# A change to a kernel

A Trainium2 kernel in raw Bass. Each change is traced through the code before it is run; then its result is given, and at the end why.

## The inputs

From the reference program:

~~~python
D_MODEL = 2048
BATCH = 1
SEQ = 256
DEPTH = 2
N_MIXERS = 2
GRID_W = 64
NORM_EPS = 1e-6
MLSTM_HEADS = 4
MLSTM_V_DIM = D_MODEL // MLSTM_HEADS
MLSTM_QK_DIM = MLSTM_V_DIM // 2
MLSTM_CHUNK = 128
MLSTM_F_BIAS_LO = 3.0
MLSTM_F_BIAS_HI = 6.0
MLSTM_IN = 2 * MLSTM_HEADS * MLSTM_QK_DIM + 2 * MLSTM_HEADS * MLSTM_V_DIM + 4 * MLSTM_HEADS
ATTN_HEAD_DIM = 128
ATTN_Q_HEADS = D_MODEL // ATTN_HEAD_DIM
ATTN_KV_HEADS = 4
ATTN_GROUPS = ATTN_Q_HEADS // ATTN_KV_HEADS
ATTN_Q_BLOCK = 128
ROPE_THETA = 10000.0
ATTN_IN = (ATTN_Q_HEADS + 2 * ATTN_KV_HEADS) * ATTN_HEAD_DIM
PEER_HEADS = 8
PEER_N_KEYS = 128
PEER_EXPERTS = PEER_N_KEYS ** 2
PEER_TOPK = 16
PEER_QUERY_DIM = 256
PEER_HALF = PEER_QUERY_DIM // 2
PEER_TOKEN_BLOCK = 128
PEER_V_SCALE = PEER_HEADS ** -0.5
kernel_name = "hybrid_mlstm_axialgqa_peer_encoder"
_drawn_inputs = setup_inputs
def setup_inputs(seed: int = 0) -> dict:
    key = jax.random.key(seed)
    ks = jax.random.split(key, 17)
    n_a = (DEPTH + N_MIXERS - 1) // N_MIXERS
    n_b = DEPTH // N_MIXERS
    f32 = jnp.float32
    nrm = lambda k, shape, scale: jax.random.normal(k, shape, f32) * scale
    gain = lambda k, shape: 1.0 + 0.05 * jax.random.normal(k, shape, f32)
    nq = ATTN_Q_HEADS * ATTN_HEAD_DIM
    f_bias = jnp.linspace(MLSTM_F_BIAS_LO, MLSTM_F_BIAS_HI, MLSTM_HEADS, dtype=f32)
    base = jnp.array([0.0, 1.0, 0.0, 1.0], f32)[:, None] * f_bias[None, :]
    return {
        'x': nrm(ks[0], (BATCH, SEQ, D_MODEL), 1.0),
        'ln_mix': gain(ks[1], (DEPTH, D_MODEL)),
        'ln_ffn': gain(ks[2], (DEPTH, D_MODEL)),
        'mlstm_w_in': nrm(ks[3], (n_a, D_MODEL, MLSTM_IN), D_MODEL ** -0.5),
        'mlstm_gate_bias': base[None] + nrm(ks[4], (n_a, 4, MLSTM_HEADS), 0.1),
        'mlstm_head_norm': gain(ks[5], (n_a, MLSTM_HEADS, MLSTM_V_DIM)),
        'mlstm_w_out': nrm(ks[6], (n_a, MLSTM_HEADS * MLSTM_V_DIM, D_MODEL), (MLSTM_HEADS * MLSTM_V_DIM) ** -0.5),
        'attn_w_in': nrm(ks[7], (n_b, D_MODEL, ATTN_IN), D_MODEL ** -0.5),
        'attn_q_norm': gain(ks[8], (n_b, ATTN_HEAD_DIM)),
        'attn_k_norm': gain(ks[9], (n_b, ATTN_HEAD_DIM)),
        'attn_w_out': nrm(ks[10], (n_b, nq, D_MODEL), nq ** -0.5),
        'peer_wq': nrm(ks[11], (DEPTH, D_MODEL, PEER_HEADS * PEER_QUERY_DIM), D_MODEL ** -0.5),
        'peer_k1': nrm(ks[12], (DEPTH, PEER_N_KEYS, PEER_HALF), PEER_HALF ** -0.5),
        'peer_k2': nrm(ks[13], (DEPTH, PEER_N_KEYS, PEER_HALF), PEER_HALF ** -0.5),
        'peer_u': nrm(ks[14], (DEPTH, PEER_EXPERTS, D_MODEL), D_MODEL ** -0.5),
        'peer_v': nrm(ks[15], (DEPTH, PEER_EXPERTS, D_MODEL), PEER_V_SCALE),
    }
def setup_inputs(seed=0):
    import zlib
    import numpy as np
    out = dict(_drawn_inputs(seed))
    spreads = {}
    factors = {'attn_q_norm': 4.857, 'attn_k_norm': 4.643}
    for name, (base, spread) in spreads.items():
        noise = np.random.default_rng([zlib.crc32(name.encode()), seed]).standard_normal(out[name].shape)
        drawn = base * np.exp(spread * noise) if base else spread * noise
        out[name] = __import__('jax').numpy.asarray(drawn.astype(out[name].dtype))
    for name, factor in factors.items():
        out[name] = (out[name] * factor).astype(out[name].dtype)
    return out
~~~

## The kernel

This version passes the check below. Parts that the changes do not touch are left out, as marked.

~~~python
import concourse.bass as bass
from concourse import mybir
from contextlib import ExitStack
import numpy as np
F32 = mybir.dt.float32
F32R = mybir.dt.float32r
U32 = mybir.dt.uint32
ALU = mybir.AluOpType
ACT = mybir.ActivationFunctionType
AX = mybir.AxisListType
P = 128
GRID_W = 64
# ... lines 13 to 19 left out
C_SIN = C_COS + 256
C_KEPT = C_SIN + 128
M_TRI, M_ONES, M_MASK = 0, 256, 384
M_SEL = M_MASK + 4 * 256
M_ALL = M_SEL + 8 * 128
C_TRI, C_ONES, C_MASK, C_SEL = (C_KEPT + m for m in (M_TRI, M_ONES, M_MASK, M_SEL))
C_ALL = C_KEPT + M_ALL
# ... lines 27 to 53 left out
class Steps:
    def __init__(self, eng, sem):
        self.eng, self.sem, self.n, self.loop = eng, sem, 0, 0
    def did(self, ins):
        self.n += 1
        ins.then_inc(self.sem, 1)
        return self.loop + self.n
    def need(self, count):
        self.eng.wait_ge(self.sem, count)
def trunk_kernel(nc, consts, x, ln_mix, ln_ffn, m_w_in, m_gate_bias, m_head_norm, m_w_out,
                 a_w_in, a_q_norm, a_k_norm, a_w_out, wq, k1T, k2T, uv_tab, out):
    D = x.shape[-1]
    KT = D // P
    NB = x.shape[1] // P
# ... lines 68 to 74 left out
    HEADS = wq.shape[1]
    TOPK = 16
    CH = 512
    QK = KT // 4
    SLOT = QK * CH
    NUV = NDIAG = 6
    RING = 2 * NUV
    UNITS = NB * HEADS
    assert SLOT == D and NB == 2 and T == 256 and M_V == CH and DH == P
    with ExitStack() as ctx:
        def sb(name, cols, dt=F32, rows=P):
# ... lines 86 to 90 left out
        def parts_in(name, cols, host, at=0):
            return nc.alloc_sbuf_tensor_at(name, [P, cols], F32R, offset=placed[host] + 4 * at)
        def sem(name):
            return ctx.enter_context(nc.semaphore(name))
        const = sb("const", C_KEPT)
        shared = sb("shared", 3072)
# ... lines 97 to 99 left out
        arena = sb("arena", 3 * NB * D)
        gain = sb("gain", D)
        w_gate = sb("w_gate", KT * 16)
        bias = sb("bias", 16)
# ... lines 104 to 107 left out
        tri = [shared[:, M_TRI + d * P:M_TRI + (d + 1) * P] for d in range(2)]
        ones = shared[:, M_ONES:M_ONES + P]
        iota = const[:, C_IOTA:C_IOTA + 16]
        xb = [x_sb[:, b * D:(b + 1) * D] for b in range(NB)]
        ring = [ring_sb[:, s * SLOT:(s + 1) * SLOT] for s in range(RING)]
# ... lines 113 to 119 left out
        gatesT = ring[10][0:16, 0:T]
        xn = [arena[:, b * D:(b + 1) * D] for b in range(NB)]
        yT = arena[:, 2 * D:4 * D].rearrange("p (k t) -> p k t", t=T)
        ssq, ms, rstd = small[:, 0:2], small[:, 8:10], small[:, 16:18]
        ssq4, sq_junk = small[:, 24:32], shared[:, 2560:3072]
        EXPERTS = uv_tab.shape[1]
        uv_rows = uv_tab.rearrange("l e d -> (l e) d")
        banks = [ctx.enter_context(nc.psum_tensor(f"bank{i}", [P, CH], F32)) for i in range(8)]
        acc, trb, mis = banks[0:4], banks[4:6], banks[6:8]
        consts_in, shared_in, gain_in = sem("consts_in"), sem("shared_in"), sem("gain_in")
        x_in = [sem("x_in0"), sem("x_in1")]
        keys_in, wg_in, qkg_in = sem("keys_in"), sem("wg_in"), sem("qkg_in")
        dve_done, act_done = sem("dve_done"), sem("act_done")
        ssq_ready, ms_ready, rstd_ready, xn_ready = sem("ssq_ready"), sem("ms_ready"), sem("rstd_ready"), sem("xn_ready")
        tr_full = [sem("tr_full_act"), sem("tr_full_dve")]
        tr_out = [sem("tr_out_act"), sem("tr_out_dve")]
        tr_hi = sem("tr_hi")
        w_landed = [sem(f"w_landed{j}") for j in range(4)]
        w_hi = sem("w_hi")
        w_lo = [sem(f"w_lo{j}") for j in range(4)]
        w_used = sem("w_used")
# ... lines 141 to 146 stand in the diff
        negm_ready, en_ready, decay_ready = sem("negm_ready"), sem("en_ready"), sem("decay_ready")
        s_full, s_used, p_ready = sem("s_full"), sem("s_used"), sem("p_ready")
        h_full, h_out, msh_ready, rh_ready, h_ready = (sem(n) for n in ("h_full", "h_out", "msh_ready", "rh_ready", "h_ready"))
        sq_ready, msq_ready, rq_ready, qk_ready = (sem(n) for n in ("sq_ready", "msq_ready", "rq_ready", "qk_ready"))
        as_full, amax_ready, ap_ready, an_ready, o_full, o_hi, o_out = (sem(n) for n in ("as_full", "amax_ready", "ap_ready", "an_ready", "o_full", "o_hi", "o_out"))
        wq_landed = [sem("wq_landed0"), sem("wq_landed1")]
        wq0_landed = [sem("wq0_landed0"), sem("wq0_landed1")]
        rq_full, rq_out, sc_full, sc_out = (sem(n) for n in ("rq_full", "rq_out", "sc_full", "sc_out"))
        top_ready, gexp_ready, idx_ready, idx_taken = (sem(n) for n in ("top_ready", "gexp_ready", "idx_ready", "idx_taken"))
        uv_landed = [sem(f"uv_landed{s}") for s in range(NUV)]
        dot_done = sem("dot_done")
        v_used = sem("v_used")
        keys_landed = [sem(f"keys_landed{j}") for j in range(4)]
        bank_done = sem("bank_done")
        tanh_in, tanh_out, w_ready, diag_ready = sem("tanh_in"), sem("tanh_out"), sem("w_ready"), sem("diag_ready")
        x_out, stored = sem("x_out"), sem("stored")
        mproj = arena[:, :].rearrange("p (b n) -> p b n", b=NB)
        m_v = mproj[:, :, 2 * NQK:2 * NQK + NV]
        m_o = mproj[:, :, 2 * NQK + NV:2 * NQK + 2 * NV]
        m_h = mproj[:, :, 0:NV]
        m_qkT = ring_sb[:, 10 * SLOT:12 * SLOT].rearrange("p (k t) -> p k t", t=T)
        def m_D(u):
            return mproj[:, u // 8, (u % 8) * T:(u % 8 + 1) * T]
        m_PT = ring[11].rearrange("p (h s t) -> p h s t", h=M_HEADS, s=NB)
        g_sb, gf, ge, gd, gr, gz, gz2, gp = (sb(f"gate{i}", 32) for i in range(8))
# ... lines 172 to 175 left out
        h_junk = ring[10][:, 0:CH]
        h_bank = [acc[0], acc[1], mis[0], mis[1]]
# ... lines 178 to 180 left out
        a_k = arena[:, 0:1024].rearrange("p (b n) -> p b n", b=NB)
        a_v = arena[:, 1024:2048].rearrange("p (b n) -> p b n", b=NB)
# ... lines 183 to 201 left out
        def tile(cols, dt=F32):
# ... lines 203 to 225 left out
        GR = {}
# ... lines 227 to 240 left out
        def wait_groups(eng, first, n):
            for par in range(2):
                last = max((g for g in range(first, first + n) if g % 2 == par), default=None)
                if last is not None:
                    eng.wait_ge(tr_out[par], last // 2 + 1)
        def copy_group(eng, copy, g, dst, cols=512, rows=P):
            eng.wait_ge(tr_full[g % 2], g // 2 + 1)
            src = trb[g % 2][0:rows, 0:cols]
            if len(dst.shape) == 3:
                src = src.rearrange("p (k t) -> p k t", t=dst.shape[2])
            copy(dst, src).then_inc(tr_out[g % 2], 1)
# ... lines 252 to 260 left out
        def hi_groups(act, copy, name, groups):
            for g in groups:
                at = GR[name] + g
                act.wait_ge(tr_full[at % 2], at // 2 + 1)
                copy(norm_dst(g, actT_hi), trb[at % 2][:, :].rearrange("p (k t) -> p k t", t=P)).then_inc(tr_hi, 1)
        def lo_groups(dve, name, groups):
            for g in groups:
                at = GR[name] + g
                dve.wait_ge(tr_hi, SPLIT[name] + g + 1)
                nc.vector.tensor_tensor(norm_dst(g, actT_lo), trb[at % 2][:, :].rearrange("p (k t) -> p k t", t=P),
                                        norm_dst(g, actT_hi).bitcast(F32), ALU.subtract).then_inc(tr_out[at % 2], 1)
        def w_raw(c, j):
# ... lines 273 to 276 left out
            return ring[2 * j]
        def hi_weights(act, c, quarters):
            for j in quarters:
                if isinstance(c, int) and c == 16:
                    act.wait_ge(v_used, NUV + LAYER_TILES - 3 + j)
                    act.wait_ge(keys_landed[j], 16)
                else:
                    act.wait_ge(w_landed[j], c * 16 + 16)
                if isinstance(c, int) and c == 17 and j < 2:
                    act.wait_ge(w_used, c * 4 + (j + 1))
                nc.scalar.copy(w_hi_of[j], w_raw(c, j)).then_inc(w_hi, 1)
        def lo_weights(dve, c, quarters):
            for j in quarters:
                dve.wait_ge(w_hi, c * 4 + (j + 1))
                nc.vector.tensor_tensor(w_lo_of[j], w_raw(c, j), w_hi_of[j].bitcast(F32), ALU.subtract).then_inc(w_lo[j], 1)
# ... lines 292 to 304 left out
        W_CH = {"m_in": (0, 12), "m_out": (12, 4), "a_in": (16, 6), "a_out": (22, 4)}
        M_CHUNKS = 16
        ALL_CHUNKS = 26
        waits_passed = {"pool": sem("pool_waits_passed"), "dve": sem("dve_waits_passed")}
        def settle(eng):
            eng.sem_inc(waits_passed["pool" if eng is pool_engine[0] else "dve"], 1)
        pool_engine = [None]
        block = ctx.enter_context(nc.Block())
# ... lines 313 to 321 stand in the diff
            def load_chunks(w, first, n, column=0, skip=0):
                with sp.Fori(skip, n) as c:
                    for j in range(4):
                        sp.wait_ge(w_used, c * 4 + (4 * first + j + 1))
                        load_quarter(w, bass.ds(c * CH + column * CH, CH), ring[2 * j], j)
            def load_queries(l):
                keys = [k1T, k2T]
                for i in range(2):
                    if l:
                        sp.wait_ge(sc_out, HEADS + 1)
                    sp.dma_start(keysT[:, i * P:(i + 1) * P], keys[i][l]).then_inc(keys_in, 16)
                rows = wq.rearrange("l h p n -> (l h p) n")
                def load(h, slots=wq_slot, landed=wq_landed):
                    for i in range(2):
                        sp.dma_start(slots[i].rearrange("p k n -> p (k n)"),
                                     rows[bass.ds(h * P + l * HEADS * P, P), i * SLOT:(i + 1) * SLOT]).then_inc(landed[i], 16)
                load(0, wq0_slot, wq0_landed)
                load(1)
# ... lines 340 to 346 stand in the diff
            sp.dma_start(bias[:, :], m_gate_bias[0].rearrange("t h -> (t h)").partition_broadcast(P)).then_inc(wg_in, 16)
            load_chunks(m_w_in[0], *W_CH["m_in"], skip=1)
            load_chunks(m_w_out[0], *W_CH["m_out"])
            sp.wait_ge(h_ready, 8)
            load_queries(0)
            for i, g in enumerate((a_q_norm, a_k_norm)):
                sp.dma_start(qkgain[:, i * P:(i + 1) * P], g[0].partition_broadcast(P)).then_inc(qkg_in, 16)
            sp.wait_ge(rq_full, HEADS + 1)
            sp.wait_ge(v_used, NUV + LAYER_TILES - 2)
            for j in range(4):
                load_quarter(a_w_in[0], slice(4 * CH, 5 * CH), w_raw(16, j), j, keys_landed)
                sp.sem_inc(w_landed[j], 16)
            for j in range(2):
                load_quarter(a_w_in[0], slice(5 * CH, 6 * CH), w_raw(17, j), j)
            for j in range(2, 4):
                sp.wait_ge(w_used, 4 * 17 + j + 1)
                load_quarter(a_w_in[0], slice(5 * CH, 6 * CH), w_raw(17, j), j)
            load_chunks(a_w_in[0], W_CH["a_in"][0] + 2, 4)
            load_chunks(a_w_out[0], *W_CH["a_out"])
            sp.wait_ge(o_full, A_HEADS)
            load_queries(1)
            sp.wait_ge(x_out, 4 * (NB + 1))
            sp.dma_start(out[0, 0:P, :], xb[0]).then_inc(stored, 16)
            for n in range(4):
                sp.wait_ge(x_out, 4 * (NB + 1) + n + 1)
                sp.dma_start(out[0, P:2 * P, n * CH:(n + 1) * CH], xb[1][:, n * CH:(n + 1) * CH]).then_inc(stored, 16)
            sp.wait_ge(stored, 16 * 5)
        @block.gpsimd
        def _(pool):
            pool_engine[0] = pool
            pool.wait_ge(consts_in, 16)
# ... lines 378 to 380 left out
            def norm(s, blocks=range(NB)):
                for b in blocks:
                    pool.wait_ge(ms_ready, 2 * s + b + 1)
                    rsqrt_of(rstd[:, b:b + 1], ms[:, b:b + 1], 1).then_inc(rstd_ready, 1)
            def gathers(l):
                quarters = 4 + 4 * (M_CHUNKS if l == 0 else ALL_CHUNKS)
                for u in range(UNITS):
                    gu, par = l * UNITS + u, u % 2
                    pool.wait_ge(idx_ready, gu + 1)
                    nc.gpsimd.tensor_copy(idx_cur[par][:, :], idx_next[:, :]).then_inc(idx_taken, 1)
                    pool.wait_ge(idx_taken, gu + 1)
                    for k in range(TOPK):
                        if u == 0 and k < 4:
                            pool.wait_ge(w_used, quarters - 3 + k)
                        if l == 0 and u == HEADS + 2 and k == 2:
                            norm(2, [0])
                        if u == 0 and k == FIRST_QUERY_SLOT:
                            norm(2 * l + 1, [1])
# ... lines 399 to 401 left out
                        nc.gpsimd.indirect_dma_start(
                            out=uv_slot[at], out_offset=None, in_=uv_rows,
                            in_offset=bass.IndirectOffsetOnAxis(ap=idx_cur[par][:, k:k + 1], axis=0),
                        ).then_inc(uv_landed[at], 16)
            norm(0)
# ... lines 407 to 409 left out
            norm(1, [0])
            gathers(0)
            norm(2, [1])
# ... lines 413 to 415 left out
            norm(3, [0])
            gathers(1)
        @block.scalar
        def _(act):
            st = Steps(act, act_done)
            copy = nc.scalar.copy
            act.sem_inc(acc_out, 4)
            gains = [ln_mix[0], m_head_norm[0].rearrange("h v -> (h v)"), ln_ffn[0], ln_mix[1], ln_ffn[1]]
            def load_gain(i):
                act.dma_start(gain[:, :], gains[i].partition_broadcast(P)).then_inc(gain_in, 16)
            def square(s, b):
                if s == 0:
# ... lines 428 to 434 stand in the diff
                if n:
                    act.wait_ge(ssq4_ready, n)
                nc.scalar.activation(sq_junk, xb[b][:, c * CH:(c + 1) * CH], ACT.Square,
                                     accum_out=ssq4[:, 4 * b + c:4 * b + c + 1]).then_inc(ssq4_ready, 1)
            def output_chunks(l, first):
                for c in range(3):
                    for b in range(NB):
                        square_part(l, c, b)
                    hi_weights(act, first + c + 1, [3])
                    if c < 2:
                        hi_weights(act, first + c + 2, [0])
                        copy_y(act, copy, l, c, 1)
                        hi_weights(act, first + c + 2, [1, 2])
            def split_ahead(c, quarters=3):
                hi_weights(act, c, [3])
                hi_weights(act, c + 1, range(quarters))
            def project_chunk(dst, pair, par, func=ACT.Copy, split=split_ahead):
                c = pair * 2 + par
                split(c)
                for b in range(NB):
                    if b == 0:
                        act.wait_ge(first_full, c + 1)
# ... lines 457 to 478 stand in the diff
            act.wait_ge(exp_in, 1)
            nc.scalar.activation(ge[:, 0:16], gf[:, 0:16], ACT.Exp, scale=-1.0).then_inc(exp_out, 1)
            project(mproj, 2, 4)
            def split_among_copies(c):
                hi_weights(act, c, [3])
                for q in range(3):
                    if c == 4:
                        copy_group(act, copy, GR["qk"] + 2 * q, qkT_dst(2 * q))
                    hi_weights(act, c + 1, [q])
                    if c == 5 and q == 0:
                        copy_group(act, copy, GR["a"], aT[:, :], cols=T, rows=8)
            assert GR["qk"] % 2 == 0 and GR["a"] % 2 == 0
            project_chunk(mproj, 2, 0, split=split_among_copies)
            copy_group(act, copy, GR["qk"] + 6, qkT_dst(6))
            project_chunk(mproj, 2, 1, split=split_among_copies)
            project_chunk(mproj, 3, 0)
            act.wait_ge(negm_ready, 1)
            nc.scalar.activation(m_en[:, :], m_nm[:, :], ACT.Exp).then_inc(en_ready, 1)
            for i in range(16):
                nc.scalar.activation(m_D(i), m_D(i), ACT.Exp,
                                     bias=m_negM[:, i:i + 1]).then_inc(decay_ready, 1)
            project_chunk(mproj, 3, 1)
            project(mproj, 8, 10, ACT.Sigmoid)
            project_chunk(mproj, 5, 0, ACT.Sigmoid)
# ... lines 503 to 505 left out
            for i in range(8):
# ... lines 507 to 511 left out
                st.did(nc.scalar.activation(h_junk, h_bank[i % 4][:, :], ACT.Square, accum_out=h_ssq[:, i:i + 1]))
# ... lines 513 to 527 left out
            def peer(l):
# ... lines 529 to 534 left out
                def router_scores(h, blocks=slice(0, NB)):
# ... lines 536 to 538 left out
                    act.wait_ge(rstd_ready, 2 * (2 * l + 1) + hi)
                    for b in range(lo, hi):
                        dst = scur[:, :] if (h, hi) == (0, 1) else scores_bh[:, b, h * (2 * P):(h + 1) * (2 * P)]
                        last = nc.scalar.activation(dst, mis[1][:, b * 2 * P:(b + 1) * 2 * P], ACT.Copy,
                                                    scale=rstd[:, b:b + 1])
                    last.then_inc(sc_out, 1)
                def gate_exp(gu):
                    act.wait_ge(top_ready, gu + 1)
                    nc.scalar.activation(g_exp[:, :], c_top[:, :], ACT.Exp, bias=negmax[:, :],
                                         accum_out=g_sum[:, :]).then_inc(gexp_ready, 1)
                def unit(u):
                    gu = l * UNITS + u
                    head = scored_head(u)
                    for k in range(TOPK):
# ... lines 553 to 555 left out
                        if tiles:
                            c = slice(tiles[0], k + 1)
                            act.wait_ge(tanh_in, gu * TOPK + k + 1)
                            nc.scalar.activation(e_th[:, c], e_in[:, c], ACT.Tanh, scale=GELU_C).then_inc(tanh_out, len(tiles))
                            act.wait_ge(w_ready, gu * TOPK + k + 1)
                        for t in tiles:
                            act.wait_ge(v_used, gu * TOPK + (t + 1))
                            nc.scalar.activation(diag[slot_of(gu, t)][:, :], ident, ACT.Copy,
                                                 scale=e_w[:, t:t + 1]).then_inc(diag_ready, 1)
# ... lines 565 to 570 left out
                def results(b):
                    for n in range(4):
# ... lines 573 to 576 left out
                        nc.scalar.copy(xb[b][:, n * CH:(n + 1) * CH], acc[n][:, :]).then_inc(x_out, 1)
# ... lines 578 to 606 left out
            act.wait_ge(xn_ready, 6)
            load_gain(4)
            def square_heads(c, n):
                if n:
                    act.wait_ge(msq_ready, n)
                for b in range(NB):
# ... lines 613 to 616 left out
                    nc.scalar.activation(a_sq[:, b * CH:(b + 1) * CH], acc[2 * (c % 2) + b][:, :],
                                         ACT.Square).then_inc(sq_ready, 1)
# ... lines 619 to 631 left out
            for b in range(NB):
                nc.scalar.copy(a_v[:, b, :], acc[2 + b][:, :]).then_inc(acc_out, 1)
# ... lines 634 to 636 left out
            def exponents(h):
# ... lines 638 to 640 left out
                for b in range(NB):
                    nc.scalar.activation(a_P[h % 2][:, b, :], mis[h % 2][:, b * T:(b + 1) * T], ACT.Exp,
                                         bias=a_nmx[:, 2 * (h % 2) + b:2 * (h % 2) + b + 1],
                                         scale=q_scale(1 + h // 4, b, h % 4),
                                         accum_out=a_sum[:, 2 * (h % 2) + b:2 * (h % 2) + b + 1]).then_inc(ap_ready, 1)
# ... lines 646 to 650 left out
            for c in range(2):
                hi_weights(act, 19 + c, [3])
                hi_weights(act, 20 + c, range(2))
                copy_queries(c)
                hi_weights(act, 20 + c, [2])
                square_heads(19 + c, 2 + c)
            hi_weights(act, 21, [3])
            for h in range(2):
                exponents(h)
            hi_weights(act, 22, range(2))
# ... lines 661 to 663 left out
            hi_weights(act, 22, [2])
# ... lines 665 to 668 left out
            for h in range(2, A_HEADS + 2):
# ... lines 670 to 674 left out
                nc.scalar.copy(actT_hi[:, h - 2, :], acc[(h - 2) % 4][:, 0:T]).then_inc(o_hi, 1)
                if h == 6:
                    hi_weights(act, 22, [3])
                if h == 8:
                    copy_queries(3)
            hi_weights(act, 23, range(3))
            output_chunks(1, 22)
            peer(1)
        @block.tensor
        def _(pe):
            mm, tp = nc.tensor.matmul, nc.tensor.transpose
# ... lines 686 to 694 stand in the diff
                for i in range(4):
# ... lines 696 to 706 stand in the diff
                    if b == 0:
                        pe.wait_ge(w_lo[j], c + 1)
                    for k in range(QK):
                        x_hi, x_lo = (t[:, QK * j + k, b * P:(b + 1) * P] for t in (actT_hi, actT_lo))
                        w_hi_k, w_lo_k = (t[j][:, k * CH:(k + 1) * CH] for t in (w_hi_of, w_lo_of))
                        for i, (xp, wp) in enumerate(((x_hi, w_hi_k), (x_hi, w_lo_k), (x_lo, w_hi_k))):
                            last = mm(acc[2 * par + b][:, :], xp, wp, start=(j == 0 and k == 0 and i == 0),
                                      stop=(j == 3 and k == QK - 1 and i == 2), skip_group_check=True)
                    if b == 1:
                        last.then_inc(w_used, 1)
                    elif j == 3:
                        last.then_inc(first_full, 1)
                def by_quarters(c, par):
                    for j in range(4):
                        for b in range(NB):
                            quarter(c, par, b, j)
                        if after is not None:
                            after(c, j)
                def by_blocks(c):
# ... lines 726 to 738 stand in the diff
                    first += 2
                stop = end - 2 if within is not None else end
                if after is not None:
                    for c in range(first, stop):
                        by_quarters(c, c % 2)
                elif first < stop:
                    with pe.Fori(first // 2, stop // 2) as pair:
                        for par in range(2):
                            by_quarters(pair * 2 + par, par)
                if within is not None:
                    by_quarters(end - 2, 0)
                    by_blocks(end - 1)
            ROUTER_PARTS = [(side, half) for side in range(2) for half in range(2)]
            def router(l, h, parts):
                for side, half in parts:
                    if side == 0:
                        pe.wait_ge(wq_landed[half], h * 16 + l * (HEADS - 1) * 16)
                    for k in range(8 * half, 8 * half + 8):
                        last = mm(mis[0][:, side * T:(side + 1) * T], wq_slot[half][:, k % 8, side * P:(side + 1) * P],
                                  yT[:, k, :], start=(k == 0), stop=(k == KT - 1), skip_group_check=True)
                if parts[-1] == ROUTER_PARTS[-1]:
                    last.then_inc(rq_full, 1)
            def first_router(l, b, chunks):
# ... lines 762 to 764 left out
                for side in range(2):
                    for k in range(4 * chunks[0], 4 * chunks[-1] + 4):
                        last = mm(mis[0][:, side * T + b * P:side * T + (b + 1) * P],
# ... lines 768 to 771 left out
            def y_transposes(l, c, b):
# ... lines 773 to 775 left out
                for i in range(4):
                    f = 4 * c + i
                    last = tp(trb[at % 2][:, i * P:(i + 1) * P], xn[b][:, f * P:(f + 1) * P], ident)
                last.then_inc(tr_full[at % 2], 1)
            def router_scores(l, h, blocks=(0, 1)):
                n = h + (l * (HEADS + 1) + 1) if blocks != (0,) else l * (HEADS + 1)
                pe.wait_ge(rq_out, n + 1)
                for b in blocks:
                    for side in range(2):
                        i = 2 * b + side
                        last = mm(mis[1][:, i * P:(i + 1) * P], q_T[:, (2 * side + b) * P:(2 * side + b + 1) * P],
                                  keysT[:, side * P:(side + 1) * P], start=True, stop=True, skip_group_check=True)
                last.then_inc(sc_full, 1)
            def y_behind(l, first):
                def after(c, j):
                    if c > first and j == 1:
                        for b in range(NB):
                            y_transposes(l, c - first - 1, b)
                return after
            def last_chunk(l):
                def within(b, j):
                    if (b, j) == (0, 1):
                        y_transposes(l, 2, 0)
                    elif (b, j) == (0, 2):
                        first_router(l, 0, (0, 1))
                    elif (b, j) == (0, 3):
                        first_router(l, 0, (2,))
                        y_transposes(l, 3, 0)
                        first_router(l, 0, (3,))
                        pe.wait_ge(keys_in, 32 * (l + 1))
                        router_scores(l, 0, (0,))
# ... lines 807 to 814 stand in the diff
                for i, (wp, xp) in enumerate(parts):
                    last = mm(mis[0][0:16, 0:T], wp[:, k * 16:(k + 1) * 16], xp[:, k, :],
                              start=(k == 0 and i == 0), stop=(k == KT - 1 and i == 2))
            last.then_inc(gT_full, 1)
            pe.wait_ge(gT_ready, 1)
            for b in range(NB):
                last = tp(mis[1][:, b * 16:(b + 1) * 16], gatesT[:, b * P:(b + 1) * P], const[0:16, C_ID:C_ID + 16])
            last.then_inc(gates_full, 1)
            project(2, 4)
            pe.wait_ge(shared_in, 16)
            pe.wait_ge(ls_ready, 1)
            for b in range(NB):
                for d in range(2):
                    o = mis[1][:, b * 8 + d * 4:b * 8 + d * 4 + 4]
# ... lines 829 to 833 left out
            def transposed_qk(groups):
                pe.wait_ge(acc_out, 4 + 8)
                for g in groups:
                    wait_bank(pe, GR["qk"] + g)
                    for i in range(4):
                        tile, b = 2 * g + i // 2, i % 2
                        last = tp(trb[(GR["qk"] + g) % 2][:, i * P:(i + 1) * P], mproj[:, b, tile * P:(tile + 1) * P], ident)
# ... lines 841 to 847 left out
            def broadcast_a(first):
# ... lines 849 to 877 left out
            def heads_between(c, j):
# ... lines 879 to 889 left out
                pe.wait_ge(acc_out, 4 + 22)
# ... lines 891 to 924 left out
            def peer(l):
# ... lines 926 to 929 left out
                def unit(u):
                    gu, end = l * UNITS + u, u % HEADS == HEADS - 1
                    for k in range(TOPK):
# ... lines 933 to 946 left out
                        if gu == UNITS - 1 and 10 <= k < 14:
                            pe.wait_ge(xn_ready, 5)
# ... lines 949 to 989 left out
            def a_values(h):
# ... lines 991 to 993 left out
                elif h >= 2:
                    pe.wait_ge(acc_out, 4 + 2 * 21 + h - 1)
# ... lines 996 to 1003 left out
            def between(c, j):
# ... lines 1005 to 1021 left out
                if (c, j) == (21, 3):
                    pe.wait_ge(acc_out, 4 + 2 * 21)
                    a_values(0)
            def keys_first(quarter):
# ... lines 1026 to 1029 left out
                pe.wait_ge(xn_ready, 6)
# ... lines 1031 to 1036 left out
                for j in range(4):
                    wait_groups(pe, GR["n2"] + 4 + j, 1)
                    quarter(1, j)
            project(16, 22, opening=keys_first, after=between)
# ... lines 1041 to 1054 left out
            def heads_behind(quarter):
                pe.wait_ge(o_out, 13)
                quarter(0, 0)
                a_values(A_HEADS - 1)
                pe.wait_ge(o_out, 14)
                quarter(1, 0)
                for j in (1, 2, 3):
                    if j == 3:
                        pe.wait_ge(o_out, A_HEADS)
                    for b in range(NB):
                        quarter(b, j)
            project(22, 26, opening=heads_behind, within=last_chunk(1), after=y_behind(1, 22))
            peer(1)
        @block.vector
        def _(dve):
            v = nc.vector
            st = Steps(dve, dve_done)
            did, need = st.did, st.need
            copy = v.tensor_copy
# ... lines 1074 to 1082 stand in the diff
                v.scalar_tensor_tensor(out=xn[b], in0=xb[b], scalar=rstd[:, b:b + 1], in1=gain[:, :],
                                       op0=ALU.mult, op1=ALU.mult).then_inc(xn_ready, 1)
            def side_top(l, su, heads_seen):
                dve.wait_ge(sc_out, heads_seen)
                if su:
                    need(did(v.tensor_copy(scur[:, :], scores[:, su * (2 * P):(su + 1) * (2 * P)])))
                S = [scur[:, i * P:(i + 1) * P] for i in range(2)]
                R = [srep[:, i * P:(i + 1) * P] for i in range(2)]
# ... lines 1091 to 1111 left out
                n = did(v.tensor_tensor(cand[:, :].rearrange("p (a b) -> p a b", a=16),
                                        t_val[:, 0:16].unsqueeze(2).to_broadcast([P, 16, 16]),
                                        t_val[:, 16:32].unsqueeze(1).to_broadcast([P, 16, 16]), ALU.add))
                need(m)
                did(v.tensor_copy(t_idf[:, 0:16], t_idx[:, 0:16]))
                did(v.tensor_scalar(t_idf[:, 16:32], t_idx[:, 16:32], float(l * EXPERTS), None, ALU.add))
# ... lines 1118 to 1128 left out
            def chosen(gu):
# ... lines 1130 to 1143 left out
                v.scalar_tensor_tensor(out=idx_next[:, :], in0=sel_if[:, 0:16], scalar=float(P),
                                       in1=sel_if[:, 16:32], op0=ALU.mult, op1=ALU.add).then_inc(idx_ready, 1)
# ... lines 1146 to 1148 left out
            def add_output(first, l, split=None):
                stage, gain_no = 2 * l + 1, 2 * l + 2
                def add_part(c, b):
                    if b == 0:
                        dve.wait_ge(first_full, first + c + 1)
                    else:
                        dve.wait_ge(w_used, 4 + 4 * (first + c) + 4)
                    cols = slice(c * CH, (c + 1) * CH)
                    v.tensor_tensor(xb[b][:, cols], acc[2 * (c % 2) + b][:, :], xb[b][:, cols], ALU.add).then_inc(acc_out, 1)
                    dve.wait_ge(acc_out, 4 + 2 * (first + c) + b + 1)
                    v.tensor_tensor(xn[b][:, cols], xb[b][:, cols], gain[:, cols], ALU.mult).then_inc(y_ready, 1)
                def mean_square(b):
                    dve.wait_ge(ssq4_ready, 8 * l + 6 + b + 1)
                    need(did(v.tensor_reduce(ssq[:, b:b + 1], ssq4[:, 4 * b:4 * b + 4], AX.X, ALU.add)))
                    v.tensor_scalar(ms[:, b:b + 1], ssq[:, b:b + 1], 1.0 / D, EPS, ALU.mult, ALU.add).then_inc(ms_ready, 1)
                dve.wait_ge(gain_in, 16 * (gain_no + 1))
                for c in range(3):
                    for b in range(NB):
                        add_part(c, b)
                    if split is not None:
                        split(first + c)
# ... lines 1170 to 1174 left out
                chosen(l * UNITS)
                add_part(3, 1)
                scale_block(l, 0)
                mean_square(1)
            def scale_block(l, b):
                s = 2 * l + 1
                dve.wait_ge(rstd_ready, 2 * s + b + 1)
# ... lines 1182 to 1195 stand in the diff
            lo_weights(dve, 1, range(4))
            lo_weights(dve, 2, range(3))
# ... lines 1198 to 1206 stand in the diff
            def w4(t):
                return t[:, 0:16].rearrange("p (x h) -> p x h", h=4)
            v.scalar_tensor_tensor(out=w4(gf), in0=g_f, scalar=-1.0, in1=g_f, op0=ALU.mult, op1=ALU.max).then_inc(exp_in, 1)
            dve.wait_ge(exp_out, 1)
            need(did(v.tensor_scalar(gd[:, 0:16], ge[:, 0:16], 2.0, None, ALU.add)))
            need(did(v.reciprocal(gr[:, 0:16], gd[:, 0:16])))
            need(did(v.tensor_tensor(gz[:, 0:16], ge[:, 0:16], gr[:, 0:16], ALU.mult)))
            need(did(v.tensor_tensor(gz2[:, 0:16], gz[:, 0:16], gz[:, 0:16], ALU.mult)))
            need(did(v.tensor_scalar(gp[:, 0:16], gz2[:, 0:16], 1.0 / 15, None, ALU.mult)))
            for c in (13, 11, 9, 7, 5, 3):
                need(did(v.scalar_tensor_tensor(out=gp[:, 0:16], in0=gp[:, 0:16], scalar=1.0 / c, in1=gz2[:, 0:16],
                                                op0=ALU.add, op1=ALU.mult)))
            need(did(v.scalar_tensor_tensor(out=gp[:, 0:16], in0=gp[:, 0:16], scalar=1.0, in1=gz[:, 0:16],
                                            op0=ALU.add, op1=ALU.mult)))
            need(did(v.tensor_scalar(w4(gd), g_f, 0.0, None, ALU.min)))
            v.scalar_tensor_tensor(out=gls[:, :], in0=gp[:, 0:16], scalar=-2.0, in1=gd[:, 0:16],
                                   op0=ALU.mult, op1=ALU.add).then_inc(ls_ready, 1)
# ... lines 1224 to 1227 left out
            did(v.tensor_copy(gB[:, :], mis[1][:, 0:16]))
            v.tensor_tensor(w4(ga), g_i, w4(mis[1]), ALU.subtract).then_inc(a_ready, 1)
# ... lines 1230 to 1237 left out
            dve.wait_ge(shared_in, 16)
            def masked_gates(first):
                for i in (first, first + 1):
# ... lines 1241 to 1262 left out
            for i in range(8):
                head, b = i // 2, i % 2
                dve.wait_ge(s_full, i + 1)
                for d in range(2):
                    k = (d * M_HEADS + head) * 2 + b
                    dve.wait_ge(decay_ready, k + 1)
                    v.tensor_tensor_reduce(m_D(k), mis[i % 2][:, 0:T], m_D(k), M_QK ** -0.5, 0.0,
                                           ALU.mult, ALU.add, m_den[:, k:k + 1]).then_inc(s_used, 1)
# ... lines 1271 to 1282 left out
            for i in range(8):
                need(st.n - 7 + i)
                v.scalar_tensor_tensor(out=m_D(i), in0=m_D(8 + i), scalar=m_rr[:, 8 + i:9 + i],
                                       in1=m_D(i), op0=ALU.mult, op1=ALU.add).then_inc(p_ready, 1)
# ... lines 1287 to 1292 left out
            dve.wait_ge(gain_in, 32)
            FIRST_HEADS = (M_HEADS - 1) * M_V
            dve.wait_ge(acc_out, 4 + 22)
# ... lines 1296 to 1298 left out
            def head_ms(b):
                dve.wait_ge(act_done, 4 * b + 4)
                c = slice(4 * b, 4 * b + 4)
                v.tensor_scalar(h_ms[:, c], h_ssq[:, c], 1.0 / M_V, EPS, ALU.mult, ALU.add).then_inc(msh_ready, 1)
# ... lines 1303 to 1319 left out
            dve.wait_ge(acc_out, 4 + 24)
# ... lines 1321 to 1331 left out
            def split_next(last):
                def split(c):
# ... lines 1334 to 1339 left out
            def peer(l):
                def unit(u):
# ... lines 1342 to 1346 left out
                    def expert(k):
# ... lines 1348 to 1358 left out
                        v.scalar_tensor_tensor(out=e_in[:, c], in0=e_t[:, c], scalar=1.0, in1=dots[:, c],
                                               op0=ALU.add, op1=ALU.mult).then_inc(tanh_in, len(tiles))
                        need(did(v.tensor_tensor(e_p[:, c], dots[:, c], gate_cur[:, c], ALU.mult)))
                        dve.wait_ge(tanh_out, gu * TOPK + k + 1)
                        v.scalar_tensor_tensor(out=e_w[:, c], in0=e_th[:, c], scalar=1.0, in1=e_p[:, c],
                                               op0=ALU.add, op1=ALU.mult).then_inc(w_ready, len(tiles))
                    values_at, pairs_at, chosen_at = choice_at(u)
                    if u % HEADS == 0:
                        dve.wait_ge(xn_ready, 2 * (2 * l + 1) + b + 1)
# ... lines 1368 to 1388 left out
            def last_result(n):
# ... lines 1390 to 1393 left out
                copy(xb[1][:, n * CH:(n + 1) * CH], acc[n][:, :]).then_inc(x_out, 1)
# ... lines 1395 to 1417 left out
            def mean_squares(n):
# ... lines 1419 to 1422 left out
                v.tensor_scalar(q_ms[:, :], q_ssq[:, :], 1.0 / DH, EPS, ALU.mult, ALU.add).then_inc(msq_ready, 1)
            def rotate_products(c, n, b, i):
# ... lines 1425 to 1432 left out
                v.tensor_tensor(t2[:, :, :, 1], x2[:, :, :, 0],
                                s2[:, :, 1].unsqueeze(1).to_broadcast([P, HC, 64]), ALU.mult).then_inc(acc_out, 1)
                return st.n
            def rotate_sums(c, at, dst, is_key):
                for b in range(NB):
                    need(at[b])
                    dve.wait_ge(acc_out, 4 + 2 * c + b + 1)
# ... lines 1440 to 1442 left out
                    else:
                        v.tensor_tensor(out, a_t1[:, b], a_t2[:, b], ALU.add).then_inc(qk_ready, 1)
# ... lines 1445 to 1571 left out
~~~

## The check

Each version is built for the chip and then run in the instruction-level simulator with its race detector on. The run must end, and the outputs must be finite and agree with the reference within bounds. A version can fail by a data race, a semaphore race, a deadlock, NaN or inf, wrong values, a read of memory that it has not written, or a refusal by the build. The simulator fills memory that was never written with NaN and refuses most reads of bytes that still belong to an earlier tile.

## Change 1, to the kernel above

~~~diff
--- before.py
+++ after.py
@@ -141,6 +141,7 @@
         first_full = sem("first_full")
         acc_out = sem("acc_out")
         y_ready, ssq4_ready = sem("y_ready"), sem("ssq4_ready")
+        first_y_ready = sem("first_y_ready")
         wg_hi, wg_lo, gT_full, gT_ready = sem("wg_hi"), sem("wg_lo"), sem("gT_full"), sem("gT_ready")
         gates_full, exp_in, exp_out, ls_ready, cum_full = (sem(n) for n in ("gates_full", "exp_in", "exp_out", "ls_ready", "cum_full"))
         a_ready, bc_full, bc_used = sem("a_ready"), sem("bc_full"), sem("bc_used")
@@ -313,9 +314,8 @@
         @block.sync
         def _(sp):
             sp.dma_start(xb[0], x[0, 0:P, :]).then_inc(x_in[0], 16)
+            sp.dma_start(gain[:, :], ln_mix[0].partition_broadcast(P)).then_inc(gain_in, 16)
             sp.dma_start(const[:, :], consts[:, 0:C_KEPT]).then_inc(consts_in, 16)
-            sp.dma_start(gain[:, :], ln_mix[0].partition_broadcast(P)).then_inc(gain_in, 16)
-            sp.dma_start(xb[1], x[0, P:2 * P, :]).then_inc(x_in[1], 16)
             def load_quarter(w, columns, dst, j, landed=w_landed):
                 sp.dma_start(dst.rearrange("p (k n) -> p k n", n=CH),
                              w[j * CH:(j + 1) * CH, columns].rearrange("(k p) n -> p k n", p=P)).then_inc(landed[j], 16)
@@ -340,7 +340,9 @@
                 with sp.Fori(2, HEADS) as h:
                     sp.wait_ge(rq_full, h + (l * (HEADS + 1) + 1))
                     load(h)
-            for j in range(4):
+            load_quarter(m_w_in[0], slice(0, CH), ring[0], 0)
+            sp.dma_start(xb[1], x[0, P:2 * P, :]).then_inc(x_in[1], 16)
+            for j in range(1, 4):
                 load_quarter(m_w_in[0], slice(0, CH), ring[2 * j], j)
             sp.dma_start(w_gate[:, :].rearrange("p (k n) -> p k n", n=16),
                          m_w_in[0, :, 2 * NQK + 2 * NV:].rearrange("(k p) n -> p k n", p=P)).then_inc(wg_in, 16)
@@ -428,7 +430,8 @@
                     act.wait_ge(x_in[b], 16)
                 else:
                     act.wait_ge(x_out, 4 * (NB * (s // 2 - 1) + b + 1))
-                nc.scalar.activation(xn[b], xb[b], ACT.Square, accum_out=ssq[:, b:b + 1]).then_inc(ssq_ready, 1)
+                junk = arena[:, (4 + b) * D:(5 + b) * D] if s == 0 else xn[b]
+                nc.scalar.activation(junk, xb[b], ACT.Square, accum_out=ssq[:, b:b + 1]).then_inc(ssq_ready, 1)
             def square_part(l, c, b):
                 n = 8 * l + 2 * c + b
                 act.wait_ge(acc_out, 4 + 2 * (M_CHUNKS if l == 0 else ALL_CHUNKS) - 8 + 2 * c + b + 1)
@@ -457,22 +460,28 @@
                     else:
                         act.wait_ge(w_used, c * 4 + 8)
                     nc.scalar.activation(dst[:, b, bass.ds(pair * (2 * CH) + par * CH, CH)],
-                                         acc[2 * par + b][:, :], func).then_inc(acc_out, 1)
+                                         acc[2 * par + b][:, :], func, scale=rstd[:, b:b + 1]).then_inc(acc_out, 1)
             def project(dst, c0, c1, func=ACT.Copy):
                 with act.Fori(c0 // 2, c1 // 2) as pair:
                     for par in range(2):
                         project_chunk(dst, pair, par, func)
+            hi_groups(act, copy, "n0", range(0, 2))
+            hi_weights(act, 0, [0])
+            hi_groups(act, copy, "n0", range(2, 4))
+            hi_weights(act, 0, [1])
+            hi_groups(act, copy, "n0", range(4, 6))
+            hi_weights(act, 0, [2])
+            hi_groups(act, copy, "n0", range(6, 8))
+            hi_weights(act, 0, [3])
             for b in range(NB):
                 square(0, b)
-            act.dma_start(shared[:, 0:M_ALL], consts[:, C_KEPT:C_ALL]).then_inc(shared_in, 16)
-            hi_weights(act, 0, [0])
-            hi_groups(act, copy, "n0", range(0, 4))
-            hi_weights(act, 0, [1])
-            hi_groups(act, copy, "n0", range(4, 8))
-            hi_weights(act, 0, [2])
             act.wait_ge(xn_ready, 2)
             load_gain(1)
-            project_chunk(mproj, 0, 0)
+            act.dma_start(shared[:, 0:M_ALL], consts[:, C_KEPT:C_ALL]).then_inc(shared_in, 16)
+            def first_split(c):
+                hi_weights(act, 1, range(3))
+                act.wait_ge(rstd_ready, 2)
+            project_chunk(mproj, 0, 0, split=first_split)
             act.wait_ge(wg_in, 32)
             copy(w_gate_hi[:, :], w_gate[:, :]).then_inc(wg_hi, 1)
             project_chunk(mproj, 0, 1)
@@ -686,9 +695,6 @@
             pe.sem_inc(w_used, 4)
             pe.sem_inc(v_used, NUV)
             pe.wait_ge(consts_in, 16)
-            def norm(s, name, b):
-                pe.wait_ge(xn_ready, 2 * s + b + 1)
-                transposes(name, xn[b], b)
             def transposed_group(name, src, g):
                 at, q = GR[name] + g, g % 4
                 wait_bank(pe, at)
@@ -696,11 +702,15 @@
                     f = 4 * q + i
                     last = tp(trb[at % 2][:, i * P:(i + 1) * P], src[:, f * P:(f + 1) * P], ident)
                 last.then_inc(tr_full[at % 2], 1)
-            def transposes(name, src, b):
-                for g in range(4 * b, 4 * b + 4):
-                    transposed_group(name, src, g)
-                wait_groups(pe, GR[name] + 4 * b, 4)
-            def project(first, end, second=None, within=None, after=None, opening=None):
+            def first_rows(groups):
+                for g in groups:
+                    b, q = g // 4, g % 4
+                    if q < 3:
+                        pe.wait_ge(first_y_ready, 3 * b + q + 1)
+                    else:
+                        pe.wait_ge(xn_ready, b + 1)
+                    transposed_group("n0", xn[b], g)
+            def project(first, end, within=None, after=None, opening=None):
                 def quarter(c, par, b, j):
                     if j == 0:
                         pe.wait_ge(acc_out, c * 2 + (b + 1))
@@ -726,13 +736,6 @@
                     for b, j in ((0, 0), (0, 1), (0, 2), (0, 3), (1, 0), (1, 1), (1, 2), (1, 3)):
                         quarter(c, c % 2, b, j)
                         within(b, j)
-                if second is not None:
-                    for b, j in ((0, 0), (0, 1), (1, 0), (1, 1), (0, 2), (1, 2), (0, 3), (1, 3)):
-                        if (b, j) == (1, 0):
-                            second()
-                        quarter(first, 0, b, j)
-                    by_quarters(first + 1, 1)
-                    first += 2
                 if opening is not None:
                     opening(lambda b, j: quarter(first, 0, b, j))
                     by_quarters(first + 1, 1)
@@ -807,8 +810,22 @@
                     elif (b, j) == (1, 0):
                         y_transposes(l, 2, 1)
                 return within
-            norm(0, "n0", 0)
-            project(0, 2, second=lambda: norm(0, "n0", 1))
+            def first_chunk(quarter):
+                def of(b, j):
+                    wait_groups(pe, GR["n0"] + 4 * b + j, 1)
+                    quarter(b, j)
+                first_rows((0, 1))
+                of(0, 0)
+                first_rows((2, 3))
+                of(0, 1)
+                first_rows((4, 5))
+                of(1, 0)
+                of(1, 1)
+                first_rows((6, 7))
+                for j in (2, 3):
+                    for b in range(NB):
+                        of(b, j)
+            project(0, 2, opening=first_chunk)
             pe.wait_ge(wg_lo, 1)
             for k in range(KT):
                 parts = ((w_gate_hi, actT_hi), (w_gate_lo, actT_hi), (w_gate_hi, actT_lo))
@@ -1074,9 +1091,6 @@
             def norm_ms(s, b):
                 dve.wait_ge(ssq_ready, s + b + 1)
                 v.tensor_scalar(ms[:, b:b + 1], ssq[:, b:b + 1], 1.0 / D, EPS, ALU.mult, ALU.add).then_inc(ms_ready, 1)
-            def norm(s, b, gain_no):
-                norm_ms(s, b)
-                norm_rows(s, b, gain_no)
             def norm_rows(s, b, gain_no):
                 dve.wait_ge(rstd_ready, 2 * s + b + 1)
                 dve.wait_ge(gain_in, 16 * (gain_no + 1))
@@ -1182,14 +1196,25 @@
                 if b:
                     wait_groups(dve, y_group(l, 3, b), 1)
                 v.tensor_scalar(xn[b], xn[b], rstd[:, b:b + 1], None, ALU.mult).then_inc(xn_ready, 1)
-            dve.wait_ge(consts_in, 16)
+            def first_rows(b, parts):
+                dve.wait_ge(x_in[b], 16)
+                dve.wait_ge(gain_in, 16)
+                for q in parts:
+                    cols = slice(q * CH, (q + 1) * CH)
+                    v.tensor_tensor(xn[b][:, cols], xb[b][:, cols], gain[:, cols],
+                                    ALU.mult).then_inc(first_y_ready if q < 3 else xn_ready, 1)
+            first_rows(0, range(4))
+            lo_groups(dve, "n0", range(0, 2))
+            lo_weights(dve, 0, [0])
+            lo_groups(dve, "n0", range(2, 4))
+            first_rows(1, range(4))
+            lo_weights(dve, 0, [1])
+            lo_groups(dve, "n0", range(4, 6))
+            lo_weights(dve, 0, [2])
+            lo_groups(dve, "n0", range(6, 8))
+            lo_weights(dve, 0, [3])
             for b in range(NB):
-                norm(0, b, 0)
-            lo_weights(dve, 0, [0])
-            lo_groups(dve, "n0", range(0, 4))
-            lo_weights(dve, 0, [1])
-            lo_groups(dve, "n0", range(4, 8))
-            lo_weights(dve, 0, range(2, 4))
+                norm_ms(0, b)
             dve.wait_ge(wg_hi, 1)
             v.tensor_tensor(w_gate_lo[:, :], w_gate[:, :], w_gate_hi[:, :].bitcast(F32),
                             ALU.subtract).then_inc(wg_lo, 1)
@@ -1198,9 +1223,10 @@
             dve.wait_ge(gT_full, 1)
             copy(gatesT[:, :], mis[0][0:16, 0:T]).then_inc(gT_ready, 1)
             dve.wait_ge(gates_full, 1)
-            n = did(v.tensor_tensor(g_sb[:, :].rearrange("p (b g) -> p b g", b=NB),
-                                    mis[1][:, 0:32].rearrange("p (b g) -> p b g", b=NB),
-                                    bias[:, :].unsqueeze(1).to_broadcast([P, NB, 16]), ALU.add))
+            dve.wait_ge(rstd_ready, 2)
+            for b in range(NB):
+                n = did(v.scalar_tensor_tensor(out=g_sb[:, b * 16:(b + 1) * 16], in0=mis[1][:, b * 16:(b + 1) * 16],
+                                               scalar=rstd[:, b:b + 1], in1=bias[:, :], op0=ALU.mult, op1=ALU.add))
             need(n)
             g4 = g_sb[:, :].rearrange("p (b d t h) -> p (b d) t h", b=NB, d=2, t=2)
             g_i, g_f = g4[:, :, 0, :], g4[:, :, 1, :]
~~~

### Trace

1. Hunks, in order.
   - A new semaphore, `first_y_ready`.
   - SP issues `gain` before `const`, and `xb[1]` after weight quarter 0.
   - ACT `square` for s = 0 puts its junk in `arena[4D:6D]` instead of `xn[b]`.
   - `project_chunk` scales by `rstd[:, b:b+1]`. ACT's opening is reordered, and `first_split` replaces the split for chunk 0.
   - PE loses `norm`, `transposes` and `second`. It gains `first_rows` and `first_chunk`, which use `trb`, `tr_full`, `tr_out` and `acc[0..1]`.
   - DVE loses `norm` and the `consts_in` wait. It writes `xn = xb * gain` in 512-column parts, and `norm_ms` moves to the end.
   - The gate bias add becomes one `scalar_tensor_tensor` per block with `rstd`.

2. Arithmetic. The row factor `rstd` commutes with the matmul, because tokens are the output partitions. Every printed copy of m_in goes through `project_chunk`, so q, k, v get `rstd * acc`, and o gets `Sigmoid(rstd * acc)`, since ACTIVATE applies scale before the function. The printed pairs are 0, 1, 2, 3, 4 and (5,0). The copy of chunk 11 stands in omitted lines. Gates are `mis[1] * rstd + bias`, laid out as `b*16 + g`, the same as the old `(b g)` view. Only one input is in PSUM, and the scalar is a [P,1] SBUF operand. The values agree with the old formula.

3. Is `rstd` valid for all those reads? Pool writes it after `ms_ready` 1 and 2. ACT waits `rstd_ready` 2 in `first_split`, before its first scaled copy, and DVE waits 2 before the gates. The next write is Pool `norm(1, [0])`, behind `ms_ready` 3. That comes from DVE `mean_square`, which follows ACT `square_part` in m_out through `ssq4_ready`. ACT issues those after all m_in copies, so no read meets the new value.

4. First-row semaphores. DVE runs block 0 q = 0..3, then block 1. `first_y_ready` becomes 1, 2, 3 and then 4, 5, 6, and `xn_ready` becomes 1 and then 2. PE waits `3*b + q + 1`: group 0 needs 1, group 2 needs 3, group 4 needs 4, group 6 needs 6. Groups 3 and 7 need `xn_ready` 1 and 2. Only DVE increments either one. The total of 2 for stage 0 matches the later targets `2*s + b + 1`.

5. Could the opening deadlock? Running it by hand:
   - PE transposes groups 0 and 1 into the two `trb` banks. ACT copies their hi parts (`tr_hi` 2), then quarter 0 (`w_hi` 1). DVE does lo groups 0 and 1 (`tr_out` 1, 1), then `lo_weights` 0.
   - PE `of(0,0)` needs `tr_out[0]` >= 1, `w_lo[0]` >= 1 and `acc_out` >= 1, preset to 4. It goes.
   - PE groups 2 and 3 need those banks drained, which is true. ACT hi 2, 3, then quarter 1. DVE lo 2, 3, `first_rows(1)`, then lo quarter 1. `of(0,1)` needs `tr_out[1]` >= 1 and `w_lo[1]`. It goes.
   - PE groups 4 and 5, ACT hi 4, 5, DVE lo 4, 5. `of(1,0)` needs `tr_out[0]` >= 3 and `of(1,1)` needs `tr_out[1]` >= 3.
   - PE groups 6 and 7 follow. ACT reaches them after quarter 2, which needs only its DMA. DVE does lo quarter 2, lo 6, 7, then lo quarter 3 after ACT's `w_hi` 4. `of(0,2)`, `of(1,2)`, `of(0,3)` and `of(1,3)` then run.

   Each wait is fed by an instruction already reachable.

6. After the opening: ACT squares, DVE `norm_ms` twice, Pool twice, ACT `rstd_ready` 2. DVE's `wait_ge(wg_hi, 1)` comes after `norm_ms`, and `wg_hi` is raised after chunk 0's copy, so there is no circle there. `first_split` also waits for chunk 1's loads. SP issues them at `w_used` 5, 6, 7, which PE raises without needing ACT's copy of chunk 0. Chunk 1 accumulates in `acc[2..3]` with `acc_out` >= 3 and 4, met by the preset.

7. Is the order of counted increments kept? `w_used` rises at b = 1 for j = 0, 1, 2, 3, the old order. `first_full` rises at (0,3), after all eight transposed groups. `hi_weights` runs 0:[0,1,2,3], 1:[0,1,2], then `split_ahead(1)` takes 1:[3], so `w_hi` equals `4c + j + 1` throughout. `lo_weights` follows the same order.

8. Does a quarter read operands not yet made? Quarter (b, j) reads four k tiles of block b, which is group 4b + j, exactly the group `of` waits for. Its `tr_out` comes from the lo subtraction, which itself waited for `tr_hi`. The gate matmuls read all eight groups, and all eight were waited for.

9. PSUM. ACT's hi read and DVE's lo read of one `trb` bank are ordered by `tr_hi`. The next PE write to that bank follows `wait_bank`, whose body is omitted. The code calls it before each group as before, and `of` itself waits for several of those counts.

10. Junk at `arena[4D:6D]`: the arena holds 6D columns, so b = 1 ends exactly at its end. `xn` lies in 0..2D and `yT` in 2D..4D. Could live activations or weights be placed there? `mproj` spans all 6D while the projection still reads `actT` and the weights, so those cannot share it. The later `mproj` block 1 writes start at chunk 4 and come after squares → `ssq_ready` → `ms_ready` → `rstd_ready` 2 on ACT. That closes the overwrite.

11. `mproj` chunk 0 overwrites part of `xn[0]`. ACT waits `first_full` 1, which PE raises after the last transposes. The Trainium skill states that MATMULs start and complete in program order, and a transpose is a MATMUL, so those reads are over. Removing the junk write from `xn[b]` also means ACT no longer touches `xn` while DVE writes it.

12. `gain` reload: ACT issues `load_gain(1)` after `xn_ready` 2, raised by DVE's eighth product. Could an earlier product still be reading? The Trainium skill describes VectorE as a strict FIFO queue and gives in-order streaming with a drain between ops, so the seven earlier reads precede it. DVE's own `gain_in` 16 wait ties it to the first load, and the second load cannot be issued before that.

13. DVE's removed `consts_in` wait: the products and `norm_ms` use no constants. Later constant reads follow `tr_hi`, which comes from ACT after `tr_full`, raised by PE after its own `consts_in` wait. The order survives transitively. `bias` reaches DVE through ACT's `wg_in` 32 and then `wg_hi`. `shared` still has its `shared_in` waits before use.

14. Removed names: no printed line calls PE `norm`, `transposes`, `second=` or DVE `norm`. Some omitted regions could, and nothing can be said of those. One extra semaphore against the 256 on the core, of which some are reserved, is small growth.

15. Weighing: no cycle, unordered access or value error was found. The riskiest new access is the square junk in `arena[4D:6D]` together with scaled copies into the same columns, closed by `act.wait_ge(rstd_ready, 2)` in `first_split`. The forecast is a pass, with the remaining doubt in the omitted lines.

Verdict before the run: it passes the check (chance of passing: 85 in 100).

### Result

The version passed the check. It also gave the right result on a Trainium2 chip.

## Why change 1 passed

A near version deadlocked:

~~~text
DeadlockException: Deadlock detected!
simulate(): machine quiescent with 58 timeline(s) still parked — deadlock:
  core 0 I-12415: parked on SemWait { wait: SyncWait { sync_type: semaphore, id: 123, ant_name: Some("w_hi"), wait_mode: sem_ge_imm, wait_value: Some(4), wait_reg: None }, receive_overhead_ns: 7 }
  core 0 I-18524: parked on SemWait { wait: SyncWait { sync_type: semaphore, id: 128, ant_name: Some("w_used"), wait_mode: sem_ge_reg, wait_value: None, wait_reg: Some("SP_tmp_97") }, receive_overhead_ns: 0 }
[cut]
~~~

From that version to this one:

~~~diff
--- before.py
+++ after.py
@@ -473,4 +473,5 @@
             hi_weights(act, 0, [2])
             hi_groups(act, copy, "n0", range(6, 8))
+            hi_weights(act, 0, [3])
             for b in range(NB):
                 square(0, b)
@@ -478,6 +479,8 @@
             load_gain(1)
             act.dma_start(shared[:, 0:M_ALL], consts[:, C_KEPT:C_ALL]).then_inc(shared_in, 16)
-            act.wait_ge(rstd_ready, 2)
-            project_chunk(mproj, 0, 0)
+            def first_split(c):
+                hi_weights(act, 1, range(3))
+                act.wait_ge(rstd_ready, 2)
+            project_chunk(mproj, 0, 0, split=first_split)
             act.wait_ge(wg_in, 32)
             copy(w_gate_hi[:, :], w_gate[:, :]).then_inc(wg_hi, 1)
~~~

The place most easily broken is the new cycle ACT, DVE, Pool around `rstd`. Before chunk 0's scaled copy ACT must see `rstd_ready` 2. Pool raises it after `ms_ready`, which DVE's `norm_ms` raises only after `lo_weights(dve, 0, [3])`, and that waits for `w_hi` 4. ACT raises the fourth `w_hi` with `hi_weights(act, 0, [3])`.

In this version that line stands before `square(0, b)` and so before any `rstd_ready` wait, and `first_split` then splits only chunk 1's quarters 0 to 2 before waiting.

In the near version the line was absent from the opening. The fourth split came only from the default `split_ahead` inside `project_chunk(mproj, 0, 0)`, behind `act.wait_ge(rstd_ready, 2)`. ACT waited for `rstd`, DVE for `w_hi` 4. The message shows one waiter parked on `w_hi` with value 4, which fits that DVE wait, and one on `w_used` through `SP_tmp_97`, likely SP's weight loads in `load_chunks`, starved in turn. The ACT waiter is not among the printed lines; that half is read from the code. The rule, that in-order engines must not wait on each other in a circle, is decided by the code and confirmed by the message. The passing run includes a chip run with the right result.

The trace in hindsight. The forecast was right. Steps 5 and 6 decided it: the opening is run with "lo quarter 3 after ACT's `w_hi` 4", and ACT reaches `rstd_ready` 2 only afterwards, so the near version's circle does not form. Step 15, however, names the junk in `arena[4D:6D]` as riskiest, while the near version shows the order of the fourth split against `rstd_ready` to be the tighter place. Step 10's "block 1 writes start at chunk 4" is false: block 1 is columns 3D to 6D, and junk at 4D is its column 2048, chunk 4, but chunk 0 to 3 already write block 1 at 3D to 4D; only the junk overlap starts at chunk 4. Steps 2, 9 and 14 rested partly on left-out lines; the pass settles those doubts for the simulator, and the chip run agrees.

To carry over. When a scale factor moves from the operand to the copy-out, check that every split the factor's producer waits for is issued by the copying engine before it waits for the factor.
